# A change to a kernel

A Trainium2 kernel in Tile. Each change is traced through the code before it is run; then its result is given, and at the end why.

## The inputs

From the reference program:

~~~python
D_MODEL = 1024
BATCH = 1
SEQ = 256
DEPTH = 2
GRID_W = 64
CTX_LEN = 256
EPS = 1e-6
N_HEADS = 8
N_KV_HEADS = 2
HEAD_DIM = 64
GQA_GROUP = N_HEADS // N_KV_HEADS
WINDOW = 128
BLOCK = 128
ROPE_BASE = 10000.0
Q_DIM = N_HEADS * HEAD_DIM
KV_DIM = N_KV_HEADS * HEAD_DIM
FNET_GROUPS = 4
FNET_GROUP_DIM = 128
FNET_WIDTH = FNET_GROUPS * FNET_GROUP_DIM
CONV_DIM = 512
CONV_K = 3
N_BRANCH = 3
Q_OFF = 0
K_OFF = Q_OFF + Q_DIM
V_OFF = K_OFF + KV_DIM
F_OFF = V_OFF + KV_DIM
CX_OFF = F_OFF + FNET_WIDTH
CB_OFF = CX_OFF + CONV_DIM
CC_OFF = CB_OFF + CONV_DIM
GATE_OFF = CC_OFF + CONV_DIM
IN_DIM = GATE_OFF + N_BRANCH * D_MODEL
D_FF = 2816
N_EXPERTS = 8
TOP_K = 2
D_EXPERT = 3584
N_DENSE = (DEPTH + 1) // 2
N_MOE = DEPTH // 2
kernel_name = "hybrid_gated_parallel_dit_block"
_drawn_inputs = setup_inputs
def setup_inputs(seed: int = 0) -> dict:
    key = jax.random.key(seed)
    ks = jax.random.split(key, 32)
    D = D_MODEL
    nrm = lambda k, shape, s: jax.random.normal(k, shape, jnp.float32) * s
    gain = lambda k: 1.0 + nrm(k, (DEPTH, D), 0.05)
    return {
        "x": nrm(ks[0], (BATCH, SEQ, D), 1.0),
        "c": nrm(ks[1], (BATCH, D), 1.0),
        "ctx": nrm(ks[2], (BATCH, CTX_LEN, D), 1.0),
        "c_ctx": nrm(ks[3], (D,), 1.0),
        "w_mod": nrm(ks[4], (DEPTH, D, 6 * D), 0.5 * D ** -0.5),
        "b_mod": nrm(ks[5], (DEPTH, 6 * D), 0.02),
        "g_pre_mix": gain(ks[6]),
        "g_post_mix": gain(ks[7]),
        "g_pre_ffn": gain(ks[8]),
        "g_post_ffn": gain(ks[9]),
        "w_in": nrm(ks[10], (DEPTH, D, IN_DIM), D ** -0.5),
        "attn_sink": nrm(ks[11], (DEPTH, N_HEADS), 0.5),
        "w_conv": nrm(ks[12], (DEPTH, CONV_K, CONV_DIM), CONV_K ** -0.5),
        "w_attn_o": nrm(ks[13], (DEPTH, Q_DIM, D), Q_DIM ** -0.5),
        "w_fnet": nrm(ks[14], (DEPTH, FNET_WIDTH, D), FNET_WIDTH ** -0.5),
        "w_conv_out": nrm(ks[15], (DEPTH, CONV_DIM, D), CONV_DIM ** -0.5),
        "w_o": nrm(ks[16], (DEPTH, D, D), D ** -0.5),
        "w_ff_gate": nrm(ks[17], (N_DENSE, D, D_FF), D ** -0.5),
        "w_ff_up": nrm(ks[18], (N_DENSE, D, D_FF), D ** -0.5),
        "w_ff_down": nrm(ks[19], (N_DENSE, D_FF, D), D_FF ** -0.5),
        "w_router": nrm(ks[20], (N_MOE, D, N_EXPERTS), D ** -0.5),
        "b_router": nrm(ks[21], (N_MOE, N_EXPERTS), 0.01),
        "w_exp_gate": nrm(ks[22], (N_MOE, N_EXPERTS, D, D_EXPERT), D ** -0.5),
        "w_exp_up": nrm(ks[23], (N_MOE, N_EXPERTS, D, D_EXPERT), D ** -0.5),
        "w_exp_down": nrm(ks[24], (N_MOE, N_EXPERTS, D_EXPERT, D), D_EXPERT ** -0.5),
    }
def setup_inputs(seed=0):
    import zlib
    import numpy as np
    out = dict(_drawn_inputs(seed))
    spreads = {}
    factors = {'attn_sink': 26.134, 'b_router': 4.465}
    for name, (base, spread) in spreads.items():
        noise = np.random.default_rng([zlib.crc32(name.encode()), seed]).standard_normal(out[name].shape)
        drawn = base * np.exp(spread * noise) if base else spread * noise
        out[name] = __import__('jax').numpy.asarray(drawn.astype(out[name].dtype))
    for name, factor in factors.items():
        out[name] = (out[name] * factor).astype(out[name].dtype)
    return out
~~~

## The kernel

This version passes the check below. Parts that the changes do not touch are left out, as marked.

~~~python
from contextlib import ExitStack
from collections import deque
import concourse.bass as bass
import concourse.tile as tile
from concourse import mybir
from concourse._compat import with_exitstack
F32 = mybir.dt.float32
F32R = mybir.dt.float32r
BF16 = mybir.dt.bfloat16
I32 = mybir.dt.int32
AF = mybir.ActivationFunctionType
OP = mybir.AluOpType
AX = mybir.AxisListType
D = 1024
KD = 8
EPS = 1e-6
NE = 8
DFF = 2816
NFF = DFF // 128
DEX = 3584
NJ = DEX // 512
CAP = 128
Z_Q, Z_K, Z_V, Z_F, Z_CX, Z_CB, Z_CC, Z_G = 0, 4, 5, 6, 10, 14, 18, 22
FF_PARTS = (8, 8, 6)
SM = {}
_off = 0
for _n, _w in (("cc", 16), ("bmod", 96), ("g", 64), ("wconv", 24), ("sink", 16), ("brt", 8), ("wr", 64), ("erev", 8)):
    SM[_n] = (_off, _off + _w)
    _off += _w
SM_W = _off
AHEAD = 3
class Stream:
    def __init__(self, nc, raws, hl_pool, shape, ahead):
        self.nc = nc
        self.raws = raws
        self.hl_pool = hl_pool
        self.shape = shape
        self.ahead = ahead
        self.items = []
        self.raw = {}
        self.hl = deque()
        self.i_dma = 0
        self.i_do = 0
        self.spare = []
    def add(self, ap, fn=None):
        self.items.append((ap, fn))
    def loads(self):
        while self.i_dma < len(self.items) and len(self.raw) < len(self.raws):
            pool = self.raws[self.i_dma % len(self.raws)]
            t = pool.tile(self.shape, F32, name="raw", tag="raw")
            self.nc.sync.dma_start(out=t, in_=self.items[self.i_dma][0])
            self.raw[self.i_dma] = t
            self.i_dma += 1
    def split(self, t):
        pool = (self.spare.pop(0) if self.spare else None) or self.hl_pool
        h = pool.tile(self.shape, F32R, name="wh", tag="wh")
        l = pool.tile(self.shape, F32R, name="wl", tag="wl")
        self.nc.scalar.copy(h, t)
        self.nc.vector.tensor_sub(l, t, h)
        return h, l
    def one(self):
        fn = self.items[self.i_do][1]
        t = self.raw.pop(self.i_do)
        self.i_do += 1
        if fn is None:
            self.hl.append(self.split(t))
        else:
            fn(t)
        self.loads()
        return fn is None
    def pump(self, n=None):
        n = self.ahead if n is None else n
        self.loads()
        while len(self.hl) < n and self.i_do < len(self.items):
            self.one()
    def next(self):
        if not self.hl:
            self.pump(1)
        u = self.hl.popleft()
        self.pump()
        return u
def together(*gens):
    gens = list(gens)
    while gens:
        for g in list(gens):
            if next(g, None) is None:
                gens.remove(g)
def run(gen):
    for _ in gen:
        pass
@with_exitstack
def hybrid_kernel(ctx: ExitStack, tc: tile.TileContext, a: dict, out: bass.AP):
    nc = tc.nc
    PSUM = bass.MemoryType.PSUM
    def pool(name, bufs=1, side=None, space=None):
        kw = {"side": side} if side else {}
        if space is not None:
            kw["space"] = space
        return tc.tile_pool(name=name, bufs=bufs, **kw)
    cst = ctx.enter_context(pool("cst"))
    dense = ExitStack()
    hp = dense.enter_context(pool("hp"))
    mp = dense.enter_context(pool("mp"))
    ps_a = ctx.enter_context(pool("ps_a", 4, space=PSUM))
    ps_d = ctx.enter_context(pool("ps_d", 2, space=PSUM))
    ps_t = ctx.enter_context(pool("ps_t", 2, space=PSUM))
    ctx.enter_context(tc.manual_schedule())
    def bank(kind="a"):
        p = {"a": ps_a, "d": ps_d, "t": ps_t}[kind]
        return p.tile([128, 512], F32, name="bk" + kind, tag="bk" + kind)
    sm = cst.tile([128, SM_W], F32)
    nc.sync.dma_start(out=sm, in_=a["small"])
    ident = cst.tile([128, 128], F32)
    nc.sync.dma_start(out=ident, in_=a["ident"])
    x0s = ctx.enter_context(ExitStack())
    def smv(nm_, pat=None, **kw):
        v = sm[:, SM[nm_][0]:SM[nm_][1]]
        return v.rearrange(pat, **kw) if pat else v
    bmod = smv("bmod", "p (l v k) -> p l v k", l=2, v=6)
    gcol = smv("g", "p (n l k) -> p n l k", n=4, l=2)
    wconv = smv("wconv", "p (l c j) -> p l c j", l=2, c=4)
    sink = smv("sink", "p (l h) -> p l h", l=2)
    ones = cst.tile([128, 128], F32)
    nc.vector.memset(ones, 1.0)
    sil = cst.tile([128, KD, 2], F32)
    nc.scalar.activation(out=sil, in_=smv("cc", "p (k s) -> p k s", s=2), func=AF.Silu)
    silr = mp.tile([128, 2, D], F32, name="silr")
    for s, nm in enumerate(("c", "cctx")):
        src = a[nm]
        nc.gpsimd.dma_start(out=silr[:, s], in_=bass.AP(tensor=src.tensor, offset=src.offset, ap=[[0, 128], [1, D]]))
    nc.scalar.activation(out=silr, in_=silr, func=AF.Silu)
    junk = mp.tile([128, D], F32, name="junk")
    modc = [cst.tile([128, 6, 2, KD], F32, name=f"modc{l}") for l in range(2)]
    Scol = {}
    Hcol = {}
    GG = {}
    for l, w in ((0, 1), (0, 2), (1, 1), (1, 2)):
        Scol[l, w] = modc[l][:, 1 if w == 1 else 4]
        Hcol[l, w] = modc[l][:, 0 if w == 1 else 3]
    late = [None]
    def mod_finish(l, v, ns, ks, src=None):
        d = modc[l][:, v, :ns, ks]
        n = ks.stop - ks.start
        nc.vector.tensor_add(d, d if src is None else src, bmod[:, l, v, None, ks].to_broadcast([128, ns, n]))
        gi = {1: 0, 2: 1, 4: 2, 5: 3}.get(v)
        if gi is not None:
            g = gcol[:, gi, l, None, ks].to_broadcast([128, ns, n])
            if v in (1, 4):
                nc.vector.scalar_tensor_tensor(d, d, 1.0, g, op0=OP.add, op1=OP.mult)
            else:
                nc.vector.tensor_mul(d, d, g)
    def mod_unit(l, v, m, ns, form):
        def go(t):
            for s in range(ns):
                nc.vector.scalar_tensor_tensor(junk, t, 1.0, silr[:, s], op0=OP.mult, op1=OP.mult,
                                               accum_out=modc[l][:, v, s, m:m + 1])
            if m == 7:
                mod_finish(l, v, ns, slice(0, 8))
                if form != "col":
                    mod_rows(l, v, ns, form)
        return go
    def mod_rows(l, v, ns, name):
        GG[l, v] = (mp if l == 0 else late[0]).tile([128, ns, D], F32, name=name, tag=name)
        def diag(s, c):
            dg = mp.tile([128, 4, 128], F32, name="dg", tag="dg")
            for j in range(4):
                k = 4 * c + j
                nc.scalar.activation(out=dg[:, j], in_=ident, func=AF.Copy, scale=modc[l][:, v, s, k:k + 1])
            def mm():
                p = bank("t")
                nc.tensor.matmul(p, lhsT=ones, rhs=dg.rearrange("p j c -> p (j c)"), start=True, stop=True)
                evac(GG[l, v][:, s, c * 512:c * 512 + 512], p)
            defer(1, mm)
        for i, (s, c) in enumerate([(s, c) for s in range(ns) for c in range(2)]):
            defer(1 + 2 * i, lambda s=s, c=c: diag(s, c))
    pend = []
    def defer(n, fn):
        pend.append([n, fn])
    def tick():
        due = []
        for e in pend:
            e[0] -= 1
            if e[0] <= 0:
                due.append(e)
        for e in due:
            pend.remove(e)
            e[1]()
    def flush():
        while pend:
            tick()
    flip = [0]
    def evac(o, i):
        flip[0] ^= 1
        if flip[0]:
            nc.scalar.copy(o, i)
        else:
            nc.vector.tensor_copy(o, i)
    def split_act(hd, ld, src):
        nc.scalar.copy(hd, src)
        nc.vector.tensor_sub(ld, src, hd)
    def rinv_of(sp, ss):
        r = sp.tile([128, 1], F32, name="rinv", tag="rinv", bufs=4)
        nc.vector.tensor_scalar(r, ss, 1.0 / D, EPS, op0=OP.mult, op1=OP.add)
        nc.scalar.activation(out=r, in_=r, func=AF.Sqrt)
        nc.vector.reciprocal(r, r)
        return r
    def pre_norm(sp, xt, keep=None):
        xn = sp.tile([128, D], F32, name="xn", tag="xn", bufs=2)
        ss = sp.tile([128, 1], F32, name="ss", tag="ss", bufs=4)
        nc.scalar.activation(out=xn, in_=xt, func=AF.Square, accum_out=ss)
        yield 1
        r = rinv_of(sp, ss)
        yield 1
        nc.scalar.activation(out=xn, in_=xt, func=AF.Copy, scale=r[:, 0:1])
        if keep is not None:
            keep.append(xn)
        yield 1
    def to_fm(sp, xn, t, S, Hc, hH, hL):
        s = t // 2
        y = sp.tile([128, KD, 128], F32, name="yfm", tag="yfm")
        ps = []
        for c in range(2):
            p = bank("t")
            for j in range(4):
                k = c * 4 + j
                nc.tensor.transpose(p[:, j * 128:(j + 1) * 128], xn[:, k * 128:(k + 1) * 128], ident)
            ps.append(p)
        yield 1
        for j in range(4):
            for c in range(2):
                k = c * 4 + j
                pj = ps[c][:, j * 128:(j + 1) * 128]
                if c == 0:
                    nc.vector.tensor_scalar(y[:, k], pj, S[:, s, k:k + 1], Hc[:, s, k:k + 1], op0=OP.mult, op1=OP.add)
                else:
                    nc.scalar.activation(out=y[:, k], in_=pj, func=AF.Identity, scale=S[:, s, k:k + 1],
                                         bias=Hc[:, s, k:k + 1])
            if j == 1:
                yield 1
        yield 1
        tok = slice(t * 128, t * 128 + 128)
        nc.scalar.copy(hH[:, :, tok], y)
        yield 1
        nc.vector.tensor_sub(hL[:, :, tok], y, hH[:, :, tok])
        yield 1
    def post_norm(sp, p0, p1, xt, gg):
        jk = sp.tile([128, 512], F32, name="upd", tag="upd")
        ss = sp.tile([128, 2], F32, name="ss2", tag="ss2", bufs=4)
        nc.scalar.activation(out=jk, in_=p0, func=AF.Square, accum_out=ss[:, 0:1])
        nc.scalar.activation(out=jk, in_=p1, func=AF.Square, accum_out=ss[:, 1:2])
        yield 1
        s1 = sp.tile([128, 1], F32, name="ss", tag="ss", bufs=4)
        nc.vector.tensor_add(s1, ss[:, 0:1], ss[:, 1:2])
        r = rinv_of(sp, s1)
        yield 1
        for c, p in enumerate((p0, p1)):
            sl = slice(c * 512, c * 512 + 512)
            u = sp.tile([128, 512], F32, name="upd", tag="upd")
            nc.vector.scalar_tensor_tensor(u, p, r[:, 0:1], gg[:, sl], op0=OP.mult, op1=OP.mult)
            nc.vector.tensor_add(xt[:, sl], xt[:, sl], u)
            yield 1
    def both_norms(sp, p0, p1, xt, gg, keep):
        yield from post_norm(sp, p0, p1, xt, gg)
        yield from pre_norm(sp, xt, keep)
    dummy = cst.tile([128, 1], F32)
    nc.vector.memset(dummy, 1.0)
    def table(func):
        nc.scalar.activation(out=dummy, in_=dummy, func=func)
    def mm3(p, lh, ll, rh, rl, first, last):
        nc.tensor.matmul(p, lhsT=lh, rhs=rh, start=first, stop=False)
        nc.tensor.matmul(p, lhsT=lh, rhs=rl, start=False, stop=False)
        nc.tensor.matmul(p, lhsT=ll, rhs=rh, start=False, stop=last)
    def fm_tile(p, w, nk, XH, XL, tok, c0=0, width=128, mid=None):
        wh, wl = (u[:, :nk * width].rearrange("p (k c) -> p k c", c=width) for u in w)
        for k in range(nk):
            mm3(p, wh[:, k, c0:c0 + 128], wl[:, k, c0:c0 + 128], XH[:, k, tok], XL[:, k, tok], k == 0, k == nk - 1)
            if mid is not None and k % 2:
                mid()
    rawp = dense.enter_context(pool("rawp", 3))
    hlp = dense.enter_context(pool("hlp", 6))
    ws = Stream(nc, [rawp] * 3, hlp, [128, 1024], AHEAD)
    def z_order(l):
        o = [Z_K, Z_V] + [Z_Q + j for j in range(4)]
        for c in range(4):
            o += [Z_CX + c, Z_CC + c, Z_CB + c]
        return o + [Z_F + g for g in range(4)]
    def mods(l, todo):
        return [(a["wmodc"][l, v * 8 + m], mod_unit(l, v, m, ns, form)) for v, ns, form in todo for m in range(8)]
    def weave(units, extra):
        n, m = len(units), len(extra)
        d = 0
        for i, u in enumerate(units):
            while d < m and d * n <= i * m:
                ws.add(*extra[d])
                d += 1
            ws.add(u)
        for e in extra[d:]:
            ws.add(*e)
    def layer_units(l):
        u = [a["win"][l, i] for i in z_order(l)]
        for mpair in range(4):
            for m in (2 * mpair, 2 * mpair + 1):
                for b, w in enumerate(("wao", "wfn", "wco")):
                    u.append(a["win"][l, Z_G + b * 8 + m])
                    if m % 2 == 0:
                        u.append(a[w][l, mpair])
        return u
    weave(layer_units(0), mods(0, [(2, 2, "gg"), (3, 2, "col"), (4, 2, "col")]))
    for i in range(8):
        ws.add(a["wo"][0, i])
    ff_units = []
    m0 = 0
    for n in FF_PARTS:
        for m in range(m0, m0 + n):
            ff_units += [a["wfg"][m], a["wfu"][m]]
        for m in range(m0, m0 + n):
            ff_units.append(a["wfd"][m])
        m0 += n
    weave(ff_units, mods(0, [(5, 2, "gg")]) + mods(1, [(0, 2, "col"), (1, 2, "col")]))
    weave(layer_units(1), mods(1, [(2, 1, "gg1"), (3, 1, "gg3"), (4, 1, "gg4"), (5, 1, "gg2")]))
    for i in range(8):
        ws.add(a["wo"][1, i])
    xs = [None] * 4
    hH = hp.tile([128, KD, 512], F32R, name="hH", tag="hH")
    hL = hp.tile([128, KD, 512], F32R, name="hL", tag="hL")
    def load_x(xp0, xp1, q=None):
        x = [p.tile([128, D], F32, name=f"x{t}") for t, p in enumerate((xp0, xp0, xp1, xp1))]
        for t in range(4):
            src = a["x"] if t < 2 else a["ctx"]
            (q or nc.sync).dma_start(out=x[t], in_=src[(t % 2) * 128:(t % 2) * 128 + 128, :])
            yield x
    with ExitStack() as es:
        xp = es.enter_context(pool("x0", side="right"))
        sp = es.enter_context(pool("n0", side="right"))
        w0p = es.enter_context(pool("w0", 8, side="right"))
        units = [(k, v) for k in range(KD) for v in range(2)]
        w0 = []
        def load_w0(n):
            for _ in range(n):
                i = len(w0)
                if i == len(units):
                    return
                k, v = units[i]
                t = w0p.tile([128, 1024], F32, name="w0", tag="w0")
                nc.sync.dma_start(out=t, in_=a["wmodk"][k] if v == 0 else a["wmodc"][0, KD + k])
                w0.append(t)
        lx = load_x(xp, xp)
        for t in range(4):
            x = next(lx)
            load_w0(2)
        p_first = bank("d")
        xT = sp.tile([128, KD, 512], F32, name="xT")
        n_done = 0
        def column(k):
            t, u = w0[2 * k], w0[2 * k + 1]
            tv = t.rearrange("p (k c) -> p k c", c=128)
            for kk in range(KD):
                nc.tensor.matmul(p_first[:, 2 * k:2 * k + 2], lhsT=tv[:, kk], rhs=sil[:, kk, :],
                                 start=(kk == 0), stop=(kk == KD - 1))
            for s in range(2):
                nc.vector.scalar_tensor_tensor(junk, u, 1.0, silr[:, s], op0=OP.mult, op1=OP.mult,
                                               accum_out=modc[0][:, 1, s, k:k + 1])
            mod_finish(0, 0, 2, slice(k, k + 1), src=p_first[:, 2 * k:2 * k + 2, None])
            mod_finish(0, 1, 2, slice(k, k + 1))
        def affine(k):
            for s in range(2):
                xv = xT[:, k, s * 256:(s + 1) * 256]
                nc.vector.tensor_scalar(xv, xv, Scol[0, 1][:, s, k:k + 1], Hcol[0, 1][:, s, k:k + 1],
                                        op0=OP.mult, op1=OP.add)
            split_act(hH[:, k], hL[:, k], xT[:, k])
        for t in range(4):
            keep = []
            run(pre_norm(sp, x[t], keep))
            column(t)
            load_w0(2)
            for c in range(2):
                p = bank("t")
                for j in range(4):
                    k = c * 4 + j
                    nc.tensor.transpose(p[:, j * 128:(j + 1) * 128], keep[0][:, k * 128:(k + 1) * 128], ident)
                nc.scalar.copy(xT[:, 4 * c:4 * c + 4, t * 128:(t + 1) * 128], p.rearrange("p (k c) -> p k c", c=128))
        ws.loads()
        for k in range(KD):
            if k + 4 < KD:
                column(k + 4)
            affine(k)
            if k == 4:
                ws.pump(1)
        ws.pump()
    tail = []
    def run_tail(n=1):
        for _ in range(n):
            if tail:
                tail.pop(0)()
    xres = [None]
    xps = ExitStack()
    def mixing(l, ntok):
        nonlocal hH, hL
        last = l == 1
        nt = ntok // 128
        order = z_order(l)
        bes = ExitStack()
        bp = bes.enter_context(pool(f"br{l}"))
        at = bp.tile([128, 4, ntok], F32, name="at")
        co = bp.tile([128, 4, ntok], F32, name="co")
        ses = ExitStack()
        sp = ses.enter_context(pool(f"at{l}"))
        qH = sp.tile([128, 4, ntok], F32R, name="qH")
        qL = sp.tile([128, 4, ntok], F32R, name="qL")
        kH = sp.tile([128, 512], F32R, name="kH")
        kL = sp.tile([128, 512], F32R, name="kL")
        vT = sp.tile([128, 4, 128], F32, name="vT")
        nsk = sp.tile([128, 8], F32, name="nsk")
        nc.vector.tensor_scalar(nsk, sink[:, l], -1.0, None, op0=OP.mult)
        rot = sp.tile([128, 128], F32, name="rot")
        cs = sp.tile([128, 2, 256], F32, name="cs")
        maskb = sp.tile([128, 2, 128], F32, name="maskb")
        for nm, t in (("rot", rot), ("cs", cs), ("maskb", maskb)):
            nc.gpsimd.dma_start(out=t, in_=a[nm])
        def rope(dst):
            p = bank("t")
            nc.tensor.matmul(p[:, :256], lhsT=rot, rhs=dst, start=True, stop=True)
            t1 = sp.tile([128, 256], F32, name="rt", tag="rt")
            nc.vector.tensor_mul(t1, p[:, :256], cs[:, 1])
            nc.vector.tensor_mul(dst, dst, cs[:, 0])
            nc.vector.tensor_add(dst, dst, t1)
        cur = {}
        def conv(c, p):
            u = cur["cx"]
            nc.vector.tensor_mul(u, p, u)
            y = co[:, c]
            nc.vector.tensor_scalar(y, u, wconv[:, l, c, 1:2], None, op0=OP.mult)
            uv = u.rearrange("p (s n) -> p s n", n=256)
            yv = y.rearrange("p (s n) -> p s n", n=256)
            nc.vector.scalar_tensor_tensor(yv[:, :, 1:], uv[:, :, :255], wconv[:, l, c, 0:1], yv[:, :, 1:],
                                           op0=OP.mult, op1=OP.add)
            nc.vector.scalar_tensor_tensor(yv[:, :, :255], uv[:, :, 1:], wconv[:, l, c, 2:3], yv[:, :, :255],
                                           op0=OP.mult, op1=OP.add)
        def z_done(i, p):
            if i <= Z_V:
                n = ntok if i < Z_K else 512
                z = sp.tile([128, 512], F32, name="zt", tag="zt", bufs=3)
                nc.scalar.activation(out=z[:, :n], in_=p[:, :n], func=AF.Copy, scale=0.125 if i < Z_K else 1.0)
                def rest():
                    if i == Z_V:
                        p = bank("t")
                        for t in range(4):
                            nc.tensor.transpose(p[:, t * 128:(t + 1) * 128], z[:, t * 128:(t + 1) * 128], ident)
                        evac(vT, p.rearrange("p (t c) -> p t c", c=128))
                        return
                    rope(z[:, :256])
                    if i == Z_K:
                        split_act(kH, kL, z)
                    else:
                        split_act(qH[:, i], qL[:, i], z[:, :ntok])
                defer(2, rest)
            elif i < Z_CX:
                evac(fz[0][:, i - Z_F], p[:, :ntok])
            elif i < Z_CB:
                cx = sp.tile([128, ntok], F32, name="cx", tag="cx", bufs=2)
                nc.scalar.copy(cx, p[:, :ntok])
                cur["cx"] = cx
            elif i >= Z_CC:
                conv(i - Z_CC, p[:, :ntok])
            else:
                nc.vector.tensor_mul(co[:, i - Z_CB], co[:, i - Z_CB], p[:, :ntok])
        def z_tile(i, kind, mid=None):
            p = bank(kind)
            n = 512 if i in (Z_K, Z_V) else ntok
            fm_tile(p[:, :n], ws.next(), KD, hH, hL, slice(0, n), mid=mid)
            z_done(i, p)
            tick()
        fz = [None]
        if last:
            st = [(i, bank("a"), ws.next()) for i in order[:2]]
            for i, p, w in st:
                fm_tile(p[:, :256], w, KD, hH, hL, slice(0, 256))
            ws.ahead = AHEAD
            for n, i in enumerate(order[2:6]):
                z_tile(i, "d")
                if n == 0:
                    run_tail()
            run_tail()
            for i, p, w in st:
                fm_tile(p[:, 256:], w, KD, hH, hL, slice(256, 512))
                z_done(i, p)
        else:
            for i in order[:6]:
                z_tile(i, "a")
        def attention():
            batches = [(0, 0), (0, 1)] + ([] if last else [(1, 0), (1, 1)])
            P = {}
            def geom(b):
                s, qt = b
                k0, nk = (0, 4) if s == 0 else (2, 2)
                return s, qt, k0, nk, slice(s * 256 + qt * 128, s * 256 + qt * 128 + 128)
            def probs(b, kv):
                s, qt, k0, nk, tk = geom(b)
                rows = slice(kv * 64, kv * 64 + 64)
                keys = slice(k0 * 128, (k0 + nk) * 128)
                sk = sink[:, l, kv * 4:kv * 4 + 4]
                mx = sp.tile([128, 4], F32, name="mx", tag="mx", bufs=2)
                nm = sp.tile([128, 4], F32, name="nm", tag="nm", bufs=2)
                den = sp.tile([128, 4], F32, name="den", tag="den", bufs=2)
                es_ = sp.tile([128, 4], F32, name="es", tag="es", bufs=2)
                def scores(g):
# ... lines 507 to 516 left out
                    h = slice(2 * g, 2 * g + 2)
                    nc.vector.scalar_tensor_tensor(nm[:, h], mx[:, h], -1.0, nsk[:, kv * 4 + 2 * g:kv * 4 + 2 * g + 2],
                                                   op0=OP.mult, op1=OP.min)
                    return sl
                def exps(g, sl):
                    for j in (2 * g, 2 * g + 1):
                        nc.scalar.activation(out=P[b, kv][:, j, :nk * 128], in_=sl[j - 2 * g], func=AF.Exp,
                                             bias=nm[:, j:j + 1], accum_out=den[:, j:j + 1])
                s0 = scores(0)
                yield 1
                P[b, kv] = sp.tile([128, 4, 512], F32, name="P", tag="P", bufs=2)
                exps(0, s0)
                s1 = scores(1)
                nc.vector.tensor_add(es_, sk, nm)
                yield 1
                exps(1, s1)
                nc.scalar.activation(out=es_, in_=es_, func=AF.Exp)
                yield 1
                nc.vector.tensor_add(den, den, es_)
                nc.vector.reciprocal(den, den)
                p = P[b, kv]
                for j in range(4):
                    pj = p[:, j, :nk * 128]
                    if j % 2:
                        nc.vector.tensor_scalar(pj, pj, den[:, j:j + 1], None, op0=OP.mult)
                    else:
                        nc.scalar.activation(out=pj, in_=pj, func=AF.Copy, scale=den[:, j:j + 1])
                yield 1
            def pv(b):
                s, qt, k0, nk, tk = geom(b)
                o = bank("a")
                PT = {}
                def tr(kt):
                    for kv in range(2):
                        p = bank("t")
                        for j in range(4):
                            nc.tensor.transpose(p[:, j * 128:(j + 1) * 128], P[b, kv][:, j, kt * 128:(kt + 1) * 128],
                                                ident)
                        t = sp.tile([128, 512], F32, name="PT", tag="PT", bufs=4)
                        evac(t, p)
                        PT[kt, kv] = t
                def mm(kt):
                    for kv in range(2):
                        r = slice(kv * 64, kv * 64 + 64)
                        nc.tensor.matmul(o[r, :], lhsT=vT[:, k0 + kt, r], rhs=PT[kt, kv],
                                         start=(kt == 0), stop=(kt == nk - 1))
# ... lines 563 to 572 left out
            yield from probs(batches[0], 0)
            for n, b in enumerate(batches):
                yield from probs(b, 1)
                nx = None
# ... lines 577 to 589 left out
        def mid():
            state[0] += 1
            while state[1] * 4 * (len(fill) - 1) <= state[0] * n_steps:
                next(att, None)
                state[1] += 1
# ... lines 595 to 602 left out
        sH = brp.tile([128, 3, 4, ntok], F32R, name="sH")
        sL = brp.tile([128, 3, 4, ntok], F32R, name="sL")
        atH, fnH, coH = (sH[:, i] for i in range(3))
        atL, fnL, coL = (sL[:, i] for i in range(3))
        with pool(f"ff{l}") as sp:
            fz[0] = sp.tile([128, 4, ntok], F32, name="fz")
            cdsd = sp.tile([128, 256], F32, name="cdsd")
            cnsn = sp.tile([128, 2, 2, 256], F32, name="cnsn")
            for nm, t in (("cdsd", cdsd), ("cnsn", cnsn)):
                nc.gpsimd.dma_start(out=t, in_=a[nm])
            for n, i in enumerate(order[18:]):
                z_tile(i, "d")
                for h in ((atH, atL, at), (coH, coL, co)):
                    split_act(h[0][:, n], h[1][:, n], h[2][:, n])
            A = {}
            def st1(g):
                A[g] = sp.tile([128, nt, 256], F32, name="fA", tag="fA", bufs=2)
                for t2 in range(nt // 2):
                    p = bank("t")
                    for t in range(2):
                        tt = 2 * t2 + t
                        nc.tensor.matmul(p[:, t * 256:(t + 1) * 256], lhsT=fz[0][:, g, tt * 128:(tt + 1) * 128],
                                         rhs=cdsd, start=True, stop=True)
                    evac(A[g][:, 2 * t2:2 * t2 + 2], p.rearrange("p (t c) -> p t c", c=256))
            def st2(g):
                p = bank("d")
                for s in range(ntok // 256):
                    o = p[:, s * 256:(s + 1) * 256]
                    for n2 in range(2):
                        for part in range(2):
                            nc.tensor.matmul(o, lhsT=A[g][:, 2 * s + n2, part * 128:(part + 1) * 128],
                                             rhs=cnsn[:, part, n2], start=(n2 == 0 and part == 0),
                                             stop=(n2 == 1 and part == 1))
                split_act(fnH[:, g], fnL[:, g], p[:, :ntok])
# ... lines 637 to 644 left out
        mgH = mgp.tile([128, KD, ntok], F32R, name="mgH")
        mgL = mgp.tile([128, KD, ntok], F32R, name="mgL")
        allt = slice(0, ntok)
        ws.ahead = 2
        with pool(f"gs{l}") as sp:
            for mpair in range(4):
                wb = []
                for mm in range(2):
                    m = 2 * mpair + mm
                    acc = sp.tile([128, ntok], F32, name="acc", tag="acc")
                    for b, (bH, bL) in enumerate(((atH, atL), (fnH, fnL), (coH, coL))):
                        pg = bank("a")[:, :ntok]
                        fm_tile(pg, ws.next(), KD, hH, hL, allt)
                        sg = sp.tile([128, ntok], F32, name="sg", tag="sg", bufs=2)
                        nc.scalar.activation(out=sg, in_=pg, func=AF.Sigmoid)
                        if mm == 0:
                            wb.append(ws.next())
# ... lines 662 to 677 left out
        xr = xres[0]
        gg = GG[l, 2]
        wes = ExitStack()
        sp = wes.enter_context(pool(f"wn{l}", side="right"))
        xes = ExitStack()
        ws.spare = [None] * (6 - len(ws.hl)) + [xes.enter_context(pool(f"wx{l}", 2, side="right"))] * 2
        if l == 0:
            hH = hp.tile([128, KD, 512], F32R, name="hH", tag="hH")
            hL = hp.tile([128, KD, 512], F32R, name="hL", tag="hL")
        def wo_mm(p, w, u, t):
            wh, wl = (v.rearrange("p (k c) -> p k c", c=512) for v in w)
            tok = slice(t * 128, t * 128 + 128)
            for k2 in range(2):
                k = u * 2 + k2
                nc.tensor.matmul(p, lhsT=mgH[:, k, tok], rhs=wh[:, k2], start=(k == 0), stop=False)
                nc.tensor.matmul(p, lhsT=mgL[:, k, tok], rhs=wh[:, k2], start=False, stop=False)
                nc.tensor.matmul(p, lhsT=mgH[:, k, tok], rhs=wl[:, k2], start=False, stop=(k == 7))
# ... lines 695 to 697 left out
        def fin(t):
            return both_norms(sp, pc[t][0], pc[t][1], xr[t], gg[:, t // 2], xns)
        def fm(t):
            return to_fm(sp, xns[t], t, Scol[0, 2], Hcol[0, 2], hH, hL)
# ... lines 702 to 716 left out
        if l == 0:
            tail.append(lambda: together(fin(3), fm(2)))
            def rest():
                run(fm(3))
                wes.close()
# ... lines 722 to 724 left out
        else:
            run(post_norm(sp, pc[1][0], pc[1][1], xr[1], gg[:, 0]))
            xes.close()
            wes.close()
            mes.close()
    def dense_ffn():
        nonlocal hH, hL
        xr = xres[0]
        gg = GG[0, 5] if (0, 5) in GG else None
        with pool("ffn") as fp:
            f = fp.tile([128, 4, D], F32, name="f")
# ... lines 736 to 738 left out
            for part, n in enumerate(FF_PARTS):
                hdH = fp.tile([128, 8, 512], F32R, name="hdH", tag="hdH")
                hdL = fp.tile([128, 8, 512], F32R, name="hdL", tag="hdL")
                def hidden(i, pg, pu):
                    sg = fp.tile([128, 512], F32, name="fsg", tag="fsg", bufs=2)
                    nc.scalar.activation(out=sg, in_=pg, func=AF.Silu)
                    nc.vector.tensor_mul(sg, sg, pu)
                    split_act(hdH[:, i], hdL[:, i], sg)
                i = 0
                if part == 0:
# ... lines 749 to 758 left out
                    table(AF.Silu)
                    for u, (p, w) in enumerate(st):
                        fm_tile(p[:, 256:], w, KD, hH, hL, slice(256, 512))
                        if u % 2:
# ... lines 763 to 768 left out
                    fm_tile(pg, ws.next(), KD, hH, hL, slice(0, 512))
                    fm_tile(pu, ws.next(), KD, hH, hL, slice(0, 512))
                    hidden(i, pg, pu)
                    tick()
                    i += 1
                def down(p, w, i, t, c):
                    tok = slice(t * 128, t * 128 + 128)
                    sl = slice(c * 512, c * 512 + 512)
                    wh, wl = w
                    nc.tensor.matmul(p, lhsT=hdH[:, i, tok], rhs=wh[:, sl], start=(i == 0), stop=False)
                    nc.tensor.matmul(p, lhsT=hdL[:, i, tok], rhs=wh[:, sl], start=False, stop=False)
                    nc.tensor.matmul(p, lhsT=hdH[:, i, tok], rhs=wl[:, sl], start=False, stop=(i == n - 1))
                if part < 2:
                    pf = [[bank("a"), None] for _ in range(4)]
                    for t, kd in enumerate("ddtt"):
                        pf[t][1] = bank(kd)
                    for i in range(n):
                        w = ws.next()
                        for t in range(4):
                            for c in range(2):
                                down(pf[t][c], w, i, t, c)
                    for t in range(4):
                        for c in range(2):
                            d = f[:, t, c * 512:c * 512 + 512]
                            if part == 0:
                                evac(d, pf[t][c])
                            else:
                                nc.vector.tensor_add(d, pf[t][c], d)
                    m0 += n
            flush()
            hH = hp.tile([128, KD, 512], F32R, name="hH", tag="hH")
            hL = hp.tile([128, KD, 512], F32R, name="hL", tag="hL")
            gg = GG[0, 5]
            nes = ExitStack()
            sp = nes.enter_context(pool("fnrm", side="right"))
            wd = []
            xns = []
            table(AF.Sqrt)
            def fin(t):
                return both_norms(sp, f[:, t, :512], f[:, t, 512:], xr[t], gg[:, t // 2], xns)
            def fm(t):
                return to_fm(sp, xns[t], t, Scol[1, 1], Hcol[1, 1], hH, hL)
            ws.ahead = 0
            for t in range(4):
                pt = [bank("d" if t == 2 else "a") for _ in range(2)]
                for i in range(n):
                    if t == 0:
                        wd.append(ws.next())
                    for c in range(2):
                        down(pt[c], wd[i], i, t, c)
                    if t >= 2 and i == 1:
                        together(fin(t - 1), fm(t - 2))
                if t == 3:
                    ws.ahead = 2
                    ws.pump()
                for c in range(2):
                    d = f[:, t, c * 512:c * 512 + 512]
                    nc.vector.tensor_add(d, pt[c], d)
                if t == 0:
                    run(fin(0))
            run(fin(3))
            hes.close()
            tail.append(lambda: run(fm(2)))
            def rest():
                run(fm(3))
                nes.close()
                xps.close()
                late[0] = ctx.enter_context(pool("late", side="right"))
            tail.append(rest)
    mixing(0, 512)
    dense_ffn()
    mixing(1, 256)
    xr = xres[0]
    dense.close()
    mo = ctx.enter_context(pool("mo"))
    rp = ctx.enter_context(pool("mraw", 5))
    mh = ctx.enter_context(pool("mhl", 3))
    iota = cst.tile([128, CAP], F32)
    nc.gpsimd.iota(iota, pattern=[[1, CAP]], base=0, channel_multiplier=0, allow_small_or_imprecise_dtypes=True)
    onesb = cst.tile([128, 128], BF16)
    nc.vector.memset(onesb, 1.0)
    trib = cst.tile([128, 128], BF16)
    nc.vector.memset(trib, 1.0)
    nc.gpsimd.affine_select(out=trib, in_=trib, pattern=[[1, 128]], compare_op=OP.is_gt, fill=0.0, base=0,
                            channel_multiplier=-1)
    h2H = mo.tile([128, 2, D], F32R, name="h2H")
    h2L = mo.tile([128, 2, D], F32R, name="h2L")
    f = mo.tile([128, 2, D], F32, name="fm")
    lg = mo.tile([128, 2, NE], F32, name="lg")
    gate = mo.tile([128, 2, NE], F32, name="gate")
    mask = mo.tile([128, 2, NE], F32, name="mask")
    maskh = mo.tile([128, 2, NE], BF16, name="maskh")
    rank = mo.tile([128, 2, NE], F32, name="rank")
    nc.vector.memset(f, 0.0)
    wr = smv("wr", "p (k e) -> p k e", e=NE)
    with pool("rt") as sp:
        for t in range(2):
            keep = []
            run(pre_norm(sp, xr[t], keep))
            xn = keep[0]
            nc.vector.tensor_mul(xn, xn, GG[1, 4][:, 0])
            nc.vector.tensor_add(xn, xn, GG[1, 3][:, 0])
            split_act(h2H[:, t], h2L[:, t], xn)
            hf = sp.tile([128, KD, 128], F32, name="hf", tag="hf")
            for c in range(2):
                p = bank("t")
                for j in range(4):
                    k = c * 4 + j
                    nc.tensor.transpose(p[:, j * 128:(j + 1) * 128], xn[:, k * 128:(k + 1) * 128], ident)
                evac(hf[:, 4 * c:4 * c + 4], p.rearrange("p (k c) -> p k c", c=128))
            p = bank("d")
            for k in range(KD):
                nc.tensor.matmul(p[:, :NE], lhsT=hf[:, k], rhs=wr[:, k], start=(k == 0), stop=(k == KD - 1))
            nc.vector.tensor_add(lg[:, t], p[:, :NE], smv("brt"))
        def small(n, w=NE, dt=F32):
            return sp.tile([128, 2, w], dt, name=n)
        erev = smv("erev")[:, None, :].to_broadcast([128, 2, NE])
        oh = []
        mv = []
        for r in range(2):
            m = small(f"m{r}", 1)
            nc.vector.reduce_max(out=m, in_=lg, axis=AX.X)
            e = small(f"e{r}")
            nc.vector.tensor_tensor(e, lg, m.to_broadcast([128, 2, NE]), op=OP.is_equal)
            nc.vector.tensor_mul(e, e, erev)
            b = small(f"b{r}", 1)
            nc.vector.reduce_max(out=b, in_=e, axis=AX.X)
            nc.vector.tensor_tensor(e, e, b.to_broadcast([128, 2, NE]), op=OP.is_equal)
            mv.append(m)
            oh.append(e)
            if r == 0:
                nc.vector.scalar_tensor_tensor(lg, e, -3.0e38, lg, op0=OP.mult, op1=OP.add)
        dl = small("dl", 1)
        nc.vector.tensor_sub(dl, mv[1], mv[0])
        nc.scalar.activation(out=dl, in_=dl, func=AF.Exp)
        w1 = small("w1", 1)
        nc.vector.tensor_scalar(w1, dl, 1.0, None, op0=OP.add)
        nc.vector.reciprocal(w1, w1)
        nc.vector.tensor_mul(dl, dl, w1)
# ... lines 908 to 919 left out
        nc.vector.scalar_tensor_tensor(rank, p[:, :2 * NE].rearrange("p (t e) -> p t e", e=NE), 1.0, mask,
                                       op0=OP.add, op1=OP.mult)
        nc.vector.tensor_scalar(rank, rank, -1.0, None, op0=OP.add)
        cnt = mo.tile([128, NE + 1], I32, name="cnt")
        mxc = mo.tile([128, 1], F32, name="mxc")
# ... lines 925 to 927 left out
    def prep(e, base):
        P = mo.tile([128, 2, CAP], F32R, name="P1", tag="P1", bufs=2)
        rk = rank
        if base:
            rk = mo.tile([128, 2, NE], F32, name="rk2", tag="rk2")
            nc.vector.tensor_scalar(rk, rank, float(-base), None, op0=OP.add)
        for t in range(2):
            nc.vector.tensor_scalar(P[:, t], iota, rk[:, t, e:e + 1], None, op0=OP.is_equal)
        xH = mo.tile([128, KD, CAP], F32R, name="xeH", tag="xeH", bufs=2)
        xL = mo.tile([128, KD, CAP], F32R, name="xeL", tag="xeL", bufs=2)
# ... lines 938 to 946 left out
        PT = mo.tile([128, 256], F32R, name="PT1", tag="PT1", bufs=2)
# ... lines 948 to 954 left out
        gs = mo.tile([128, 1], F32, name="gs", tag="gs", bufs=2)
        nc.scalar.copy(gs, p[:, 256:257])
        return xH, xL, PT, gs
    def experts(stream, which, base):
        seq = [(e, j) for e in which for j in range(NJ)]
        for i, ej in enumerate(seq):
            for h in range(2):
                stream.add(a["weg"][ej[0], ej[1], h])
# ... lines 963 to 972 left out
        def combine(e, py, pr_):
            xH, xL, PT, gs = pr_
            yH = mo.tile([128, D], F32R, name="yH", tag="yH")
            yL = mo.tile([128, D], F32R, name="yL", tag="yL")
            for c in range(2):
                sl = slice(c * 512, c * 512 + 512)
                nc.scalar.activation(out=yH[:, sl], in_=py[c], func=AF.Copy, scale=gs[:, 0:1])
                nc.vector.scalar_tensor_tensor(yL[:, sl], py[c], gs[:, 0:1], yH[:, sl], op0=OP.mult, op1=OP.subtract)
            def late():
                for t in range(2):
                    for c in range(2):
                        sl = slice(c * 512, c * 512 + 512)
                        p = bank("t")
                        nc.tensor.matmul(p, lhsT=PT[:, t * 128:(t + 1) * 128], rhs=yH[:, sl], start=True, stop=False)
                        nc.tensor.matmul(p, lhsT=PT[:, t * 128:(t + 1) * 128], rhs=yL[:, sl], start=False, stop=True)
                        nc.vector.tensor_add(f[:, t, sl], p, f[:, t, sl])
            defer(2, late)
        def gemm_up(p, xH, xL):
            for h in range(2):
                wh, wl = (v.rearrange("p (k c) -> p k c", c=512) for v in stream.next())
                for k4 in range(4):
                    k = 4 * h + k4
                    nc.tensor.matmul(p, lhsT=xH[:, k], rhs=wh[:, k4], start=(k == 0), stop=False)
                    nc.tensor.matmul(p, lhsT=xL[:, k], rhs=wh[:, k4], start=False, stop=False)
                    nc.tensor.matmul(p, lhsT=xH[:, k], rhs=wl[:, k4], start=False, stop=(k == KD - 1))
        prev = None
        def transposes(pv):
            hid = pv["hid"]
            p = bank("t")
            for kk in range(4):
                nc.tensor.transpose(p[:, kk * 128:(kk + 1) * 128], hid[:, kk * 128:(kk + 1) * 128], ident)
            hH_ = mo.tile([128, 4, 128], F32R, name="htH", tag="htH", bufs=2)
            hL_ = mo.tile([128, 4, 128], F32R, name="htL", tag="htL", bufs=2)
            split_act(hH_, hL_, p.rearrange("p (k c) -> p k c", c=128))
            pv["hT"] = (hH_, hL_)
# ... lines 1008 to 1026 left out
        for n, e in enumerate(which):
            for j in range(NJ):
# ... lines 1029 to 1034 left out
                sg = mo.tile([128, 512], F32, name="esg", tag="esg", bufs=2)
                nc.scalar.activation(out=sg, in_=pg, func=AF.Silu)
                hid = mo.tile([128, 512], F32, name="ehid", tag="ehid", bufs=2)
                nc.vector.tensor_mul(hid, sg, pu)
# ... lines 1039 to 1059 left out
def _layout(inputs):
# ... lines 1061 to 1064 left out
    def cols(w, width, kn):
        K, N = w.shape[-2:]
        lead = w.shape[:-2]
        w = w.reshape(*lead, kn, 128, N // width, width)
        n = len(lead)
        w = w.transpose(*range(n), n + 2, n + 1, n, n + 3)
        return c(w.reshape(*lead, N // width, 128, kn * width))
# ... lines 1072 to 1096 left out
    def put(n, v):
        sm[:, SM[n][0]:SM[n][1]] = v.reshape(128, -1)
# ... lines 1099 to 1102 left out
    put("g", g.reshape(4, 2, 8, 128).transpose(3, 0, 1, 2))
    put("wconv", f["w_conv"].reshape(2, 3, 4, 128).transpose(3, 0, 2, 1))
    put("sink", np.broadcast_to(f["attn_sink"].reshape(1, 16), (128, 16)))
    put("brt", np.broadcast_to(f["b_router"].reshape(1, 8), (128, 8)))
# ... lines 1107 to 1133 left out
def kernel(**inputs):
# ... lines 1135 to 1141 left out
    for name, v in arrays.items():
        feed["in_" + name] = v
        args[name] = nc.dram_tensor("in_" + name, v.shape, mybir.dt.from_np(v.dtype), kind="ExternalInput").ap()
    out = nc.dram_tensor("out_0", (256, 1024), F32, kind="ExternalOutput").ap()
# ... lines 1146 to 1150 left out
~~~

## The check

Each version is built for the chip and then run in the instruction-level simulator with its race detector on. The run must end, and the outputs must be finite and agree with the reference within bounds. A version can fail by a data race, a semaphore race, a deadlock, NaN or inf, wrong values, a read of memory that it has not written, or a refusal by the build. The simulator fills memory that was never written with NaN and refuses most reads of bytes that still belong to an earlier tile. Tile gives a tile its slot at its first write; tiles of one tag take their slots in the order in which the code first writes them, while other ready work may be reordered; a deadlock over slots is found when the kernel is built.

## Change 1, to the kernel above

~~~diff
--- before.py
+++ after.py
@@ -159,7 +159,7 @@
                 if form != "col":
                     mod_rows(l, v, ns, form)
         return go
-    def mod_rows(l, v, ns, name):
+    def mod_rows(l, v, ns, name, wait=0):
         GG[l, v] = (mp if l == 0 else late[0]).tile([128, ns, D], F32, name=name, tag=name)
         def diag(s, c):
             dg = mp.tile([128, 4, 128], F32, name="dg", tag="dg")
@@ -172,7 +172,7 @@
                 evac(GG[l, v][:, s, c * 512:c * 512 + 512], p)
             defer(1, mm)
         for i, (s, c) in enumerate([(s, c) for s in range(ns) for c in range(2)]):
-            defer(1 + 2 * i, lambda s=s, c=c: diag(s, c))
+            defer(1 + 2 * i + wait, lambda s=s, c=c: diag(s, c))
     pend = []
     def defer(n, fn):
         pend.append([n, fn])
@@ -305,7 +305,9 @@
                     if m % 2 == 0:
                         u.append(a[w][l, mpair])
         return u
-    weave(layer_units(0), mods(0, [(2, 2, "gg"), (3, 2, "col"), (4, 2, "col")]))
+    u0 = layer_units(0)
+    weave(u0[:22], [])
+    weave(u0[22:], mods(0, [(2, 2, "gg"), (3, 2, "col"), (4, 2, "col")]))
     for i in range(8):
         ws.add(a["wo"][0, i])
     ff_units = []
@@ -316,8 +318,10 @@
         for m in range(m0, m0 + n):
             ff_units.append(a["wfd"][m])
         m0 += n
-    weave(ff_units, mods(0, [(5, 2, "gg")]) + mods(1, [(0, 2, "col"), (1, 2, "col")]))
-    weave(layer_units(1), mods(1, [(2, 1, "gg1"), (3, 1, "gg3"), (4, 1, "gg4"), (5, 1, "gg2")]))
+    weave(ff_units[:50], mods(0, [(5, 2, "gg")]) + mods(1, [(0, 2, "col"), (1, 2, "col")])
+          + mods(1, [(v, 1, "col") for v in (2, 3, 4, 5)]))
+    weave(ff_units[50:], [])
+    weave(layer_units(1), [])
     for i in range(8):
         ws.add(a["wo"][1, i])
     xs = [None] * 4
@@ -429,7 +433,7 @@
             u = cur["cx"]
             nc.vector.tensor_mul(u, p, u)
             y = co[:, c]
-            nc.vector.tensor_scalar(y, u, wconv[:, l, c, 1:2], None, op0=OP.mult)
+            nc.scalar.activation(out=y, in_=u, func=AF.Copy, scale=wconv[:, l, c, 1:2])
             uv = u.rearrange("p (s n) -> p s n", n=256)
             yv = y.rearrange("p (s n) -> p s n", n=256)
             nc.vector.scalar_tensor_tensor(yv[:, :, 1:], uv[:, :, :255], wconv[:, l, c, 0:1], yv[:, :, 1:],
@@ -834,6 +838,8 @@
                 nes.close()
                 xps.close()
                 late[0] = ctx.enter_context(pool("late", side="right"))
+                for i, (v, nm) in enumerate(((2, "gg1"), (3, "gg3"), (4, "gg4"), (5, "gg2"))):
+                    mod_rows(1, v, 1, nm, wait=4 * i)
             tail.append(rest)
     mixing(0, 512)
     dense_ffn()
~~~

### Trace

1. The hunks in order.
- `mod_rows` gains `wait=0`.
- Its `diag` calls are deferred by `1 + 2 * i + wait`.
- Layer 0 stream: the first 22 units carry no modulation item. The other units carry 24 extras.
- FFN stream: `ff_units[:50]` carries 8 + 16 + 32 = 56 extras. `ff_units[50:]` and layer 1 carry none.
- `conv`: the first product into `y` moves from VectorE to ScalarE, touching `cx`, `co` and `wconv`.
- `rest` in `dense_ffn` now calls `mod_rows(1, v, 1, nm, wait=4*i)` four times, touching pool `late`, tag `dg` and PSUM tag `bkt`.

2. Unit counts. `z_order` gives 2 + 4 + 12 + 4 = 22 units. Each `mpair` gives 6 gates and 3 projections, so 36 units follow and a layer has 58. `u0[:22]` is therefore exactly the z part. The FFN has 8·3 + 8·3 + 6·3 = 66 units, and `[:50]` plus `[50:]` keeps their order. With an empty `extra`, `d < m` is false at once and only `ws.add(u)` runs. `next()` skips modulation items because `one()` runs their `fn` and appends nothing to `hl`. Each consumer still receives the same weight.

3. Layer 0 extras: n=36, m=24. Extra 0 stands before unit 0 of this part. Extra 7, the end of v=2, needs 7·36 <= 24i, so i=11. Extra 23 needs 828 <= 24i, so i=35, before the last gate unit. Are `Scol[0, 2]` and `Hcol[0, 2]` complete when `to_fm` reads them? The last gate unit cannot be popped before extra 23 has run, and `mod_finish` is emitted there. `fm` comes no earlier than the output-projection part. This closes.

4. `GG[0, 2]` is now created in the second `mpair` instead of before unit 17 of 58. Is it filled before `post_norm` reads `gg`? For ns=2 the diags fall at ticks 1, 3, 5, 7 and the last `mm` at tick 8. The key exists when `gg = GG[l, 2]` is evaluated, because extra 7 precedes gate units that are still to be popped. Whether ticks or a flush run in the gate loop or just after it lies in lines 662 to 677 and 695 to 716, left out. The printed lines give some evidence. In the passing version `gg2` finished at extra 31 of 32 over 58 units, before unit 57, the very last gate unit. Its `dg` tile is in `mp`, which `dense.close()` ends right after `mixing(1, 256)`, and no flush stands between the two. So ticks or a flush must exist late in `mixing`. The new `mod_rows` call has 25 more units to go, much more room than `gg2` had. No printed line contradicts completion, but this remains a residual risk.

5. FFN extras: n=50, m=56. Extra 0 is before unit 0. Extra 7, the end of `(5, 2, "gg")`, needs 350 <= 56i, so i=7. Extra 54 needs 2700 <= 56·49=2744, so it precedes unit 49. Extra 55 follows unit 49. Units 50 to 65 are all popped in part 2, so extra 55 runs before the norms, and so do v=0,1 of layer 1, which `Scol[1, 1]` and `Hcol[1, 1]` need.

6. `GG[0, 5]` and `GG[0, 2]` share tag `gg` in `mp` with one slot. Could the new tile take its slot before `fin(3)` has read the old one? Extra 7 moved from unit 20 to unit 7. The `mod_rows` call only makes the tile, and a slot is taken at the first write. That write is in `mm`, two ticks after the unit. `tail` holds `fin(3)`. Printed code places `table(AF.Silu)` after the omitted opening of part 0, and the second-half products and the `tick()` in the regular loop come later. Opening units are held in `st`. With six `hlp` pairs, only units 0 to 5 can be live, and extra 7 is after them. Even with the two `wx` pairs, units 6 and 7 could be reached, but two ticks are still needed. Part of dense_ffn is left out, yet the bounded pairs keep the order. `flush()` precedes `gg = GG[0, 5]`, which closes its fill.

7. New products with ns=1 write `modc[1][:, v, 0, m]` through `accum_out`, and `mod_finish` uses `:1`. The later `mod_rows(1, v, 1, nm)` reads only s=0 and k=0..7. All eight columns of v=2..5 were written in the FFN. `modc` is in `cst`, so it lives on. v=2 and 5 are multiplied by their gain, and v=4 gets (1+d)·g, once each as before. `silr` and `junk` are in `mp`, still open.

8. `rest` runs in `mixing(1)` at the second `run_tail()`, just after `late[0]` is assigned. The four names are `gg1`, `gg3`, `gg4`, `gg2`, with keys 2, 3, 4, 5, the same tiles as before at 4 KiB per partition each. The stream no longer calls `late[0].tile` before that, so `None` is never met. Later right-side pools stack above `late`, as the order of opening requires.

9. `dg` has one slot. With wait 0, 4, 8, 12 the diags fall at ticks 1, 3, 5, 7, 9, 11, 13, 15 and the `mm` calls at 2, 4, ..., 16. `tick` first collects what is due and then runs it, so an `mm` deferred by 1 runs at the next tick. Each `dg` is read before its successor is first written in code order. `flush` keeps the same alternation. Sixteen ticks are supplied by the 16 `z_tile` calls of `order[6:]` if the fill calls each of them once. Even without that count, the late ticks from step 4 serve the rest, and `GG[1, 2]` needs only four.

10. Does the `bank("t")` in `mm` hang against attention? `mm` writes one bank and evacuates it at once. `pv` transposes do the same. The banks of `scores` are left out. Deferred `mm` calls for `gg1` already fell in this stretch in the passing version (extra 7 before unit 13), and the V transpose and `rope` also use this tag from ticks. The lines of `scores` stay unseen.

11. `conv`: `u` is complete after `tensor_mul(u, p, u)` on VectorE. ScalarE then reads it in SBUF and writes `y` in SBUF, and VectorE updates `y` in place. Tile makes both cross-engine waits. A per-partition scale is a legal ACTIVATE operand; the Trainium skill, "ScalarE: Activation LUTs", gives `func(scale * in + bias)` in fp32 and lists copy among the filler functions of every set, so no wrong table is met. The value is the same product. `cx` has two slots and its last readers follow in code order.

12. Ranking: no certain fault emerges. The riskiest access is the read of `GG[0, 2]` by `post_norm` after its later creation. The printed `dense.close()` just after `mixing(1)` implies pending work is drained late in `mixing`, which makes it likely that the fill comes before the read but does not prove it. Next is the shared `gg` slot, closed by the two-tick delay and the limit on held pairs. The forecast is a pass.

Verdict before the run: it passes the check (chance of passing: 84 in 100).

### Result

The version passed the check.

## Why change 1 passed

A near version deadlocked:

~~~text
DeadlockException: Deadlock detected!
Tile raw_6854 (needed by I-6855, InstDMACopy from kernel.py::51) is waiting for a slot of tag 'raw' (without tag= or offset=, a tile's tag is its name) of pool 'rawp' (bufs=3); all of that tag's slots are held by raw_6571, raw_6612, raw_6735.
Tile dg_6781 (needed by I-6782, InstActivation from kernel.py::168) is waiting for a slot of tag 'dg' (without tag= or offset=, a tile's tag is its name) of pool 'mp' (bufs=1); all of that tag's slots are held by dg_6776.
[cut]
~~~

From that version to this one:

~~~diff
--- before.py
+++ after.py
@@ -160,5 +160,5 @@
                     mod_rows(l, v, ns, form)
         return go
-    def mod_rows(l, v, ns, name):
+    def mod_rows(l, v, ns, name, wait=0):
         GG[l, v] = (mp if l == 0 else late[0]).tile([128, ns, D], F32, name=name, tag=name)
         def diag(s, c):
@@ -173,5 +173,5 @@
             defer(1, mm)
         for i, (s, c) in enumerate([(s, c) for s in range(ns) for c in range(2)]):
-            defer(1 + 2 * i, lambda s=s, c=c: diag(s, c))
+            defer(1 + 2 * i + wait, lambda s=s, c=c: diag(s, c))
     pend = []
     def defer(n, fn):
@@ -839,6 +839,6 @@
                 xps.close()
                 late[0] = ctx.enter_context(pool("late", side="right"))
-                for v, nm in ((2, "gg1"), (3, "gg3"), (4, "gg4"), (5, "gg2")):
-                    mod_rows(1, v, 1, nm)
+                for i, (v, nm) in enumerate(((2, "gg1"), (3, "gg3"), (4, "gg4"), (5, "gg2"))):
+                    mod_rows(1, v, 1, nm, wait=4 * i)
             tail.append(rest)
     mixing(0, 512)
~~~

The place most likely to break is tag `dg` in `mp`, which has one slot. `mod_rows` splits its work: `diag` writes `dg` on ScalarE, and `defer(1, mm)` emits its only reader one tick later. In the near version four calls each with `defer(1 + 2 * i, ...)` put four diags due on tick 1, so the second `dg` is written in code before the first one's matmul. Its message fits: `dg_6781`, needed by the activation I-6782, waits for the slot that `dg_6776` holds, and the five-number gap matches one tile plus four activations with no matmul between (likely).

ScalarE then stalls. The weight splits behind it (`self.nc.scalar.copy(h, t)`) do not run, so `raw_6854` finds all three `rawp` slots held. The matmul that reads `dg_6776` likely waits for a `bank("t")` slot, and the evacuations that would free one stand behind the stalled ScalarE. The printed message is cut, so this last link is likely.

With `wait=4 * i` the diags fall on ticks 1, 3, 5, 7, 9, 11, 13, 15 and the matmuls on 2, 4, up to 16. `tick` collects due entries before running them, so every reader precedes the next writer. The rule, that under `tc.manual_schedule()` a one-slot tile needs its reader emitted before its successor's first write where that reader depends on work behind the write, comes from the code's emission order and the message.

On a chip. No chip run of this version is shown, and a pass in the simulator leaves that open.

The trace in hindsight. The forecast was right. Step 9 decided it: its tick list, recounted, is exact (two diags per call, shifts 0, 4, 8, 12; 16 `z_tile` calls in `order[6:]`). 

Step 12 ranks `GG[0, 2]` first and does not name `dg`, whose fault the near version shows, although step 9 had closed it. Steps 4, 6 and 10 rest partly on left-out lines: late ticks or a flush in `mixing`, the opening of part 0 in `dense_ffn`, and the banks in `scores`. The pass settles, for the simulator, that `gg` is filled in time, that its slot is handed over, and that the added `bank("t")` uses do not hang.

To carry over. When deferred helpers that write a one-slot tile are started together, list each writer's and reader's tick across all calls and check that every reader is emitted before the next writer.
